# Hybrid layer stack with recurrence, pooling, attention, feed-forward and routed experts

A Trainium2 kernel in Tile, and a series of changes to it. Each change is traced through the code, then its result is given.

The kernel keeps 512 positions of width 1024 as eight chunks `xT` and passes them through a gated linear recurrence, feed-forward layers, windowed pooling, attention mixers and layers of sixteen routed experts. `Jobs` runs a list of closures in order: it loads weight pieces ahead into the twelve buffers of tag `slot`, splits some of them into a high and a low part, and releases each piece after its last job. TensorE forms products of the high and low parts (`mm3`) in one-bank accumulators, six of tag `acc` and two of tag `aux`, while ScalarE, VectorE and GpSimd normalise, gate and split the results into pages of tag `pg`, of which there are 42. The modulation vectors are columns of `mod[l]`, written four at a time by `mod_job` or two at a time by `modv_job`. The recorded reads and writes of each tile order the engines against each other.

## The inputs

The reference program's inputs, by name, type and shape:

~~~text
x: float32 [1, 512, 1024]
c: float32 [1, 1024]
w_mod: float32 [2, 1024, 6144]
b_mod: float32 [2, 6144]
norm_mix_g: float32 [2, 1024]
norm_ffn_g: float32 [2, 1024]
lru_w_y: float32 [1, 1024, 1024]
lru_b_y: float32 [1, 1024]
lru_w_in: float32 [1, 1024, 1024]
lru_b_in: float32 [1, 1024]
lru_conv_w: float32 [1, 4, 1024]
lru_conv_b: float32 [1, 1024]
lru_w_a: float32 [1, 4, 256, 256]
lru_b_a: float32 [1, 4, 256]
lru_w_x: float32 [1, 4, 256, 256]
lru_b_x: float32 [1, 4, 256]
lru_lambda: float32 [1, 1024]
lru_w_out: float32 [1, 1024, 1024]
lru_b_out: float32 [1, 1024]
pool_w: float32 [1, 4, 256, 256]
pool_scale: float32 [1, 1024]
ffn_w1: float32 [2, 1024, 4096]
ffn_w2: float32 [2, 4096, 1024]
final_norm_g: float32 [1024]
norm_mix_2: float32 [2, 1024]
w_in_2: float32 [2, 1024, 2336]
q_norm_a_2: float32 [2, 64]
k_norm_a_2: float32 [2, 64]
rpb_2: float32 [2, 6, 15, 31]
cq_norm_2: float32 [2, 256]
w_uq_2: float32 [2, 256, 576]
ckv_norm_2: float32 [2, 128]
w_ukv_2: float32 [2, 128, 768]
q_norm_b_2: float32 [2, 96]
k_norm_b_2: float32 [2, 96]
conv_w_2: float32 [2, 3, 256]
out_norm_2: float32 [2, 1024]
w_out_2: float32 [2, 1024, 1024]
norm_ffn_2: float32 [2, 1024]
w_router_2: float32 [2, 1024, 16]
b_router_2: float32 [2, 16]
w_gate_2: float32 [2, 16, 1024, 1024]
w_up_2: float32 [2, 16, 1024, 1024]
w_down_2: float32 [2, 16, 1024, 1024]
~~~

## The kernel

This version passes the check below. Parts that the changes do not touch are left out, as marked.

~~~python
from contextlib import ExitStack
import numpy as np
import concourse.bass as bass
import concourse.tile as tile
from concourse import mybir
from concourse._compat import with_exitstack
from concourse.masks import make_identity
F32 = mybir.dt.float32
F32R = mybir.dt.float32r
AF = mybir.ActivationFunctionType
ALU = mybir.AluOpType
AX = mybir.AxisListType
PSUM = bass.MemoryType.PSUM
MUL, ADD, SUB, MAX = ALU.mult, ALU.add, ALU.subtract, ALU.max
P = 128
S = 512
D = 1024
KC = 8
DEPTH = 2
EPS = 1e-6
POOL_WINDOWS = (2, 4, 8, 16)
NS = 12
NP = 42
NPAD = 4
VOFF, NV = {}, 0
# ... lines 26 to 32 left out
COFF, NCONST = {}, 0
# ... lines 34 to 36 left out
HA = 6
HD = 64
QK = 96
WIN0 = (0, 8, 24, 32)
NE = 16
MODV = ((0, 4), (0, 5), (0, 6), (0, 7), (1, 0), (1, 1))
NEG = np.float32(-1e30)
def _pieces(w):
    n = w.shape[1] // 256
    return np.ascontiguousarray(w.reshape(8, P, n, 256).transpose(2, 1, 0, 3)).reshape(n, P, 2048)
def prepare(inp):
# ... lines 48 to 50 left out
    o["vecs"] = np.ascontiguousarray(np.concatenate([
        a[k].reshape(-1, P).T for k in (
            "c", "norm_mix_g", "norm_ffn_g", "b_mod", "lru_b_y", "lru_b_in", "lru_conv_w", "lru_conv_b",
            "lru_b_a", "lru_b_x", "lru_lambda", "lru_b_out", "pool_scale", "final_norm_g", "norm_mix_2",
            "norm_ffn_2")] + [np.tile(a["q_norm_a_2"].T, (2, 1)), np.tile(a["k_norm_a_2"].T, (2, 1))] + [
# ... lines 56 to 98 left out
    r, cc = q // 16, q % 16
    kk = np.arange(256)
    ki, kj = kk // 32, kk % 32
    bias = np.empty((2, HA, 4, P, 256), np.float32)
    for b in range(4):
        c = 16 * b + cc
        j = WIN0[b] + kj
        lo = np.clip(c - 8, 0, 48)[:, None]
        ok = (j[None] >= lo) & (j[None] < lo + 16)
        ri = ki[None] - r[:, None] + 7
        ci = np.clip(j[None] - c[:, None] + 15, 0, 30)
# ... lines 110 to 112 left out
    for n in ("w_gate_2", "w_up_2", "w_down_2"):
        o[n] = a[n]
    return o
class Jobs:
    def __init__(self, load, load_pages, split, slots):
        self.load, self.load_pages, self.split_fn, self.slots = load, load_pages, split, slots
        self.spare, self.paged = [], {}
        self.jobs, self.pieces = [], []
        self.issued = self.held = self.extra = self.claim = 0
        self.reserve = 6
    def name(self, *pieces):
        self.pieces += pieces
        return list(range(len(self.pieces) - len(pieces), len(self.pieces)))
    def add(self, run, *pieces, ids=(), ahead=2):
        self.jobs.append((run, list(ids) + self.name(*pieces), ahead))
    def hold(self, ids):
        self.jobs[-1] += (set(ids),)
    def go(self):
        self.tiles, self.ready, self.done = {}, {}, set()
        self.splits = [i for i, p in enumerate(self.pieces) if p[1][:3] != "raw"]
        for run, ids, ahead, *hold in self.jobs:
            self.pump()
            got = [self.get(i) for i in ids]
            self.done.update(ids)
            self.ahead(ahead)
            self.pump()
            run(*got)
            for i in ids:
                if hold and i in hold[0]:
                    continue
                if self.pieces[i][1][:3] != "raw":
                    self.held -= 2
                    del self.ready[i]
                else:
                    if i in self.paged:
                        self.spare.append(self.paged.pop(i))
                    else:
                        self.held -= 1
                    del self.tiles[i]
            self.pump()
    def room(self):
        return self.slots - self.held - self.extra
    def issue(self):
        self.tiles[self.issued] = self.load(*self.pieces[self.issued])
        self.issued += 1
        self.held += 1
    def pump(self):
        while self.issued < len(self.pieces):
            keep = max(2, self.reserve - 2 * len(self.ready))
            if self.pieces[self.issued][1] == "raw0":
                keep = 2 * any(self.pieces[i][1][:3] != "raw" for i in self.tiles)
            if self.room() - self.claim > keep:
                self.issue()
            elif self.spare and self.pieces[self.issued][1] == "raw0":
                t = self.paged[self.issued] = self.tiles[self.issued] = self.spare.pop(0)
                self.load_pages(self.pieces[self.issued][0], t)
                self.issued += 1
            else:
                break
    def ahead(self, n):
        self.splits = [i for i in self.splits if i not in self.done]
        for i in self.splits[:n]:
            if i not in self.ready:
                if self.room() < max(0, i + 1 - self.issued) + 2:
                    break
                self.get(i)
    def get(self, i):
        while self.issued <= i:
            self.issue()
        if self.pieces[i][1][:3] != "raw":
            if i not in self.ready:
                self.ready[i] = self.split_fn(self.tiles.pop(i), self.pieces[i][1])
                self.held += 1
            return self.ready[i]
        return self.tiles[i]
class Side:
    def __init__(self):
        self.t, self.todo, self.limit = 0.0, [], 99
    def add(self, *steps, weight=1, wait=0.0):
        self.todo.append([list(steps), self.t + wait, weight, False])
    def emit(self):
        used = sum(x[2] for x in self.todo if x[3])
# ... lines 195 to 208 left out
    def tick(self, cost):
        self.t += cost
        while self.emit():
            pass
    def drain(self):
        while self.todo:
            if not self.emit():
                self.t += 0.1
@with_exitstack
def hybrid_stack_kernel(ctx: ExitStack, tc: tile.TileContext, A: dict, out: bass.AP, stop=None):
    nc = tc.nc
    ctx.enter_context(tc.manual_schedule())
    sb = ctx.enter_context(tc.tile_pool(name="sb", bufs=1))
    ps = ctx.enter_context(tc.tile_pool(name="ps", bufs=1, space=PSUM))
    dram = ctx.enter_context(tc.tile_pool(name="dram", bufs=1, space=bass.MemoryType.DRAM))
    def page(name, dt=F32):
        return sb.tile([P, S], dt, name=name, tag="pg", bufs=NP)
    def slot(name, shape, dt=F32):
        return sb.tile([P, *shape], dt, name=name, tag="slot", bufs=NS)
    def acc(name):
        return ps.tile([P, S], F32, name=name, tag="acc", bufs=6)
    def aux(name):
        return ps.tile([P, S], F32, name=name, tag="aux", bufs=2)
    def small(name, n, bufs=1):
        return sb.tile([P, n], F32, name=name, tag=name, bufs=bufs)
    def tiny(name, n):
        if n <= 24:
            return sb.tile([P, 24], F32, name=name, tag="tiny", bufs=40)[:, :n]
        return sb.tile([P, 64], F32, name=name, tag="tiny64", bufs=4)[:, :n]
    def pad(name):
        return sb.tile([P, 576], F32, name=name, tag="pad", bufs=NPAD)
    act = nc.scalar.activation
    def tt(o, a, b, op):
        nc.vector.tensor_tensor(o, a, b, op=op)
    def ts(o, a, s1, s2, op0, op1=None):
        if op1 is None:
            nc.vector.tensor_scalar(o, a, s1, None, op0=op0)
        else:
            nc.vector.tensor_scalar(o, a, s1, s2, op0=op0, op1=op1)
    def stt(o, a, s, b, op0, op1):
        nc.vector.scalar_tensor_tensor(o, a, s, b, op0=op0, op1=op1)
    def rsum(o, i, op=ADD, **kw):
        nc.vector.tensor_reduce(o, i, axis=AX.X, op=op, **kw)
    def f32(t):
        return t.bitcast(F32)
    def bc(ap, shape):
        return ap.to_broadcast(shape)
    def mm(o, l, r, start, stop):
        nc.tensor.matmul(o, lhsT=l, rhs=r, start=start, stop=stop)
    def mm3(o, lh, ll, rh, rl, start, stop):
        mm(o, lh, rh, start, False)
        mm(o, lh, rl, False, False)
        mm(o, ll, rh, False, stop)
    def transpose(o, i):
        n = i.shape[0]
        nc.tensor.transpose(o, i, ident[:n, :n])
    def split_page(src, name, eng=None):
        hi = page(name + "h", F32R)
        act(hi, src, AF.Copy)
        lo = page(name + "l", F32R)
        (eng or nc.vector).tensor_tensor(lo, src, f32(hi), op=SUB)
        return hi, lo
    def cut(c, n=P):
        return slice(c * n, (c + 1) * n)
# ... lines 273 to 275 left out
    consts, rows, crow = late[:, :NCONST], late[:, NCONST:], late[:, :D]
    def vec(name, i=0, n=1):
        o = VOFF[name] + i
        return vecs[:, o:o + n]
    def const(name, n):
        return consts[:, COFF[name]:COFF[name] + n]
    ident = small("ident", P)
# ... lines 283 to 298 left out
    def split(raw, kind):
        n = raw.shape[1]
        hi = slot("wh", [2048], F32R)[:, :n]
        lo = slot("wl", [2048], F32R)[:, :n]
        def part(c):
            act(hi[:, c], raw[:, c], AF.Copy)
            (nc.gpsimd if kind == "split_p" else nc.vector).tensor_tensor(lo[:, c], raw[:, c], f32(hi[:, c]), op=SUB)
# ... lines 306 to 312 left out
    def load_pages(ap, t):
        for kk in range(2):
            for h in range(2):
                nc.sync.dma_start(t[kk][h], ap[:, kk, cut(h, S)])
    def spare(n):
        return [[[page("rawp") if i < n else pad("rawp")[:, :S] for h in range(2)] for kk in range(2)]
                for i in range(n + 1)]
    J = Jobs(load, load_pages, split, NS)
    SD = Side()
    def dump():
        for k in range(KC):
            nc.sync.dma_start(out[k], xT[k])
# ... lines 325 to 330 left out
    cs = sb.tile([P, KC, 32], F32, name="cs")
# ... lines 332 to 335 left out
    def mod_fin(l, b, m):
# ... lines 337 to 341 left out
        tt(mod[l][:, 4 * b:4 * b + 4], r, vec("b_mod", 48 * l + 4 * b, 4), ADD)
    def mod_flush(keep=0):
        while len(mod_wait) > keep:
            mod_fin(*mod_wait.pop(0))
    def mod_ids(l, b):
        return J.name(*[(A["w_mod"][l, b, h], "raw0" if l and b > 2 else "raw") for h in range(2)])
    def mod_job(l, b, flush=False, ahead=2, ids=None):
        def run(*raws):
            pt = acc("modp")
            for h in range(2):
                r = raws[h].rearrange("p (k n) -> p k n", k=4)
                for j in range(4):
                    mm(pt[32 * j:32 * j + 32], cs[:, 4 * h + j], r[:, j], h == 0, h == 1)
            m = page("modsb")
            act(m, pt, AF.Copy)
            mod_wait.append((l, b, m))
            mod_flush(0 if flush else 1)
        J.add(run, ids=ids or mod_ids(l, b),
              ahead=0 if l == 0 and b < 4 else ahead)
    def cond_row():
        for h in range(2):
            pt = acc("crow")
            for k in range(4):
                d = sb.tile([P, P], F32, name="diag", tag="diag", bufs=4)
                ts(d, ident, cs[:, 4 * h + k, 0:1], None, MUL)
                mm(pt[:, cut(k)], ones, d, True, True)
            act(crow[:, cut(h, S)], pt, AF.Copy)
    def modv_job(l, b, h):
        def run(raw):
            r = tiny("modv", 2)
            for t in range(2):
                c = cut(t, D)
                nc.vector.scalar_tensor_tensor(raw[:, c], raw[:, c], 1.0, crow, op0=MUL, op1=MUL,
                                               accum_out=r[:, t:t + 1])
            o = 4 * b + 2 * h
            tt(mod[l][:, o:o + 2], r, vec("b_mod", 48 * l + o, 2), ADD)
        J.add(run, (A["w_modv"][MODV.index((l, b)), h], "raw"))
    sq_sum, sq_late = {}, []
    def sq_add(k, key="x", scale=1.0, eng=None):
        q = page("sq")
        act(q, xT[k], AF.Square, scale=scale)
        sq_late.append((key, q, eng or nc.vector))
        if len(sq_late) > 1:
            sq_flush(1)
    def sq_flush(keep=0):
        while len(sq_late) > keep:
            key, q, eng = sq_late.pop(0)
            if key in sq_sum:
                eng.tensor_tensor(sq_sum[key], sq_sum[key], q, op=ADD)
            else:
                sq_sum[key] = q
# ... lines 393 to 404 left out
    def norm_stats():
# ... lines 406 to 409 left out
        nrm["R"] = rsqrt_wide(pt, D)
    def gains(l, g, sc0, ks=(0, KC), v=None):
        v = tiny("gs", 8) if v is None else v
        a, b = ks
        stt(v[:, a:b], mod[l][:, sc0 + a:sc0 + b], 1.0, vec(g, 8 * l + a, b - a), ADD, MUL)
        return v
    def norm_mod(gs, sh, ks=range(KC)):
        prev = None
        for k in [*ks, None]:
            if k is not None:
                t = page("nt")
                stt(t, xT[k], gs[:, k:k + 1], nrm["R"], MUL, MUL)
                hi = page("hh", F32R)
                act(hi, t, AF.Identity, bias=sh[:, k:k + 1])
            if prev:
                q, u, h = prev
                lo = page("hl", F32R)
                stt(lo, u, sh[:, q:q + 1], f32(h), ADD, SUB)
                hin[q] = (h, lo)
            prev = (k, t, hi)
    def lin(ws, ins, evac, n0, order=range(KC), outer="k", part=(0, KC), pt=None):
        wv = [[x.rearrange("p (k n) -> p k n", k=KC) for x in w] for w in ws]
        pt = {} if pt is None else pt
        def step(j, i):
            k = order[i]
            if j not in pt:
                pt[j] = acc("lin")
            h, l = wv[j // 2]
            mm3(pt[j], h[:, k, cut(j % 2)], l[:, k, cut(j % 2)], *ins[k], i == 0, i == KC - 1)
        js = range(2 * len(ws))
        if outer == "k":
            for i in range(*part):
                for j in js:
                    step(j, i)
            if part[1] == KC:
                for j in js:
                    evac(n0 + j, pt[j])
        else:
            for j in js:
                for i in range(KC):
                    step(j, i)
                evac(n0 + j, pt[j])
                SD.tick(5.2)
    hin = [None] * KC
    ls4, nls4, hb_a, hb_x = (tiny("lsv", 8) for _ in range(4))
    def log_sigmoid():
        lam = vec("lam", 0, 8)
        e, m, d, s, s2, q = (tiny("lsg", 8) for _ in range(6))
        ts(q, lam, -1.0, None, MUL)
        tt(e, lam, q, ALU.min)
        act(m, e, AF.Exp)
        ts(d, m, 2.0, None, ADD)
        nc.vector.reciprocal(d, d)
        tt(s, m, d, MUL)
        tt(s2, s, s, MUL)
        ts(q, s2, 1.0 / 19.0, 1.0 / 17.0, MUL, ADD)
        for o in (15, 13, 11, 9, 7, 5, 3, 1):
            tt(q, q, s2, MUL)
            ts(q, q, 1.0 / o, None, ADD)
        tt(q, q, s, MUL)
        ts(e, lam, 0.0, None, ALU.min)
        stt(ls4, q, -2.0, e, MUL, ADD)
        ts(ls4, ls4, 4.0, None, MUL)
        ts(nls4, ls4, -1.0, None, MUL)
        ts(hb_a, vec("b_a", 0, 8), 0.5, None, MUL)
        ts(hb_x, vec("b_x", 0, 8), 0.5, None, MUL)
    nc.scalar.preload_act_table_set("natural_log_exp_and_others")
    cond_row()
    for k in range(KC):
        sq_add(k)
    sq_flush()
    norm_stats()
    xc, xcs, gr, gi, hs, pin = ([None] * KC for _ in range(6))
    xrs = {}
    def in_evac(n, pt):
        xr = xrs[n] = pad("xr")
        nc.gpsimd.memset(xr[:, 0:3], 0.0)
        act(xr[:, 3:3 + S], pt, AF.Identity, bias=vec("b_in", n))
        if n % 2:
            conv(n - 1)
            conv(n)
    def conv(n):
        xr = xrs.pop(n)
        t = page("xc")
        ts(t, xr[:, 3:3 + S], vec("conv_w", 24 + n), vec("conv_b", n), MUL, ADD)
        for k in range(3):
            stt(t, xr[:, k:k + S], vec("conv_w", 8 * k + n), t, MUL, ADD)
        xc[n] = t
    def xc_split(hd):
        for n in (2 * hd, 2 * hd + 1):
            xcs[n] = split_page(xc[n], "xc", nc.gpsimd)
    def gates(w, hd):
        wv = [x.rearrange("p (a k n) -> p a k n", a=2, k=2) for x in w]
        for j in range(2):
            n = 2 * hd + j
            for ax, lst, b in ((0, gr, hb_a), (1, gi, hb_x)):
                pt = acc("gate")
                for i in range(2):
                    mm3(pt, wv[0][:, ax, i, cut(j)], wv[1][:, ax, i, cut(j)], *xcs[2 * hd + i], i == 0, i == 1)
                t = page("gate")
                act(t, pt, AF.Tanh, scale=0.5, bias=b[:, n:n + 1])
                lst[n] = t
    def lru_chain(ns):
        aa = {}
        for n in ns:
            aa[n] = page("a")
            act(aa[n], gr[n], AF.Exp, scale=ls4[:, n:n + 1], bias=ls4[:, n:n + 1])
            act(gr[n], gr[n], AF.Tanh, scale=nls4[:, n:n + 1], bias=nls4[:, n:n + 1])
        for n in ns:
            q = page("a2")
            nc.gpsimd.tensor_tensor(q, aa[n], aa[n], op=MUL)
            stt(gi[n], gi[n], 1.0, xc[n], ADD, MUL)
            stt(gr[n], q, 1.0, gr[n], ADD, MUL)
        for n in ns:
            act(gr[n], gr[n], AF.Sqrt, scale=0.25)
        for n in ns:
            nc.gpsimd.tensor_tensor(gi[n], gi[n], gr[n], op=MUL)
            hs[n] = page("hs")
            nc.vector.tensor_tensor_scan(hs[n], aa[n], gi[n], 0.0, op0=MUL, op1=ADD)
    def wp(name, i, *l):
        return (A[name][(*l, i)] if l else A[name][i], "split")
    def in_job(n):
        J.add(lambda w: lin([w], hin, in_evac, 2 * n), wp("w_in1", n), ahead=3)
    def gate_job(n):
        def run(w):
            gates(w, n)
            lru_chain(range(2 * n, 2 * n + 2))
            if n < 3:
                xc_split(n + 1)
        J.add(run, (A["w_gate1"][n], "split_p"), ahead=3)
    def y_evac(n, pt):
        y = page("y")
        act(y, pt, AF.Gelu_apprx_tanh, bias=vec("b_y", n))
        tt(y, y, hs[n], MUL)
        pin[n] = split_page(y, "p")
    def y_job(n):
        J.add(lambda w: lin([w], hin, y_evac, 2 * n), wp("w_y", n), ahead=3)
    start_pt = {}
    def start_norm(half):
        gs = gains(0, "g_mix", 8, (4 * half, 4 * half + 4))
        if half == 0:
            norm_mod(gs, mod[0][:, 0:8], range(1))
            J.get(w0[0])
            norm_mod(gs, mod[0][:, 0:8], range(1, 4))
            late_split.pop()()
        else:
            norm_mod(gs, mod[0][:, 0:8], range(4, KC))
    def start(w, n, a, b):
        pt = start_pt.setdefault(n, {})
        lin([w], hin, in_evac, 2 * n, part=(a, b), pt=pt)
        if n == 1 and b == 2:
            late_split.pop()()
        if n == 1 and a == 2:
            log_sigmoid()
        if n == 1 and b == KC:
            xc_split(0)
    mod_job(0, 0)
    mod_job(0, 2, True)
    w0 = J.name((A["w_in1"][0], "split_h"))
    m1 = mod_ids(0, 1)
    w1 = J.name((A["w_in1"][1], "split_h"))
    m3 = mod_ids(0, 3)
    J.add(lambda: start_norm(0), ahead=0)
    J.add(lambda w: start(w, 0, 0, 4), ids=w0, ahead=1)
    J.hold(w0)
    mod_job(0, 1, ids=m1)
    mod_job(0, 3, ids=m3)
    J.add(lambda w: start(w, 1, 0, 2), ids=w1, ahead=0)
    J.hold(w1)
    J.add(lambda: (mod_flush(), start_norm(1)), ahead=0)
    J.add(lambda w: start(w, 1, 2, 4), ids=w1, ahead=0)
    J.hold(w1)
    J.add(lambda w: start(w, 0, 4, KC), ids=w0, ahead=0)
    J.add(lambda w: start(w, 1, 4, KC), ids=w1, ahead=3)
    gate_job(0)
    in_job(2)
    gate_job(1)
    in_job(3)
    gate_job(2)
    modv_job(0, 4, 0)
    y_job(0)
    modv_job(0, 4, 1)
    gate_job(3)
    y_job(1)
    modv_job(0, 5, 0)
    y_job(2)
    modv_job(0, 5, 1)
    y_job(3)
    def out_bias():
        mod_flush()
        nc.scalar.preload_act_table_set("natural_log_exp_and_others")
        gb = tiny("gb", 8)
        tt(gb, mod[0][:, 16:24], vec("b_out", 0, 8), MUL)
        for k in range(KC):
            act(xT[k], xT[k], AF.Identity, bias=gb[:, k:k + 1])
    def out_evac(n, pt):
        stt(xT[n], pt, mod[0][:, 16 + n:17 + n], xT[n], MUL, ADD)
        sq_add(n)
        if n == KC - 1:
            sq_flush()
    for n in range(4):
        J.add(lambda w, n=n: lin([w], pin, out_evac, 2 * n), wp("w_out1", n))
        if n == 0:
            J.jobs.insert(-1, (out_bias, [], 2))
        modv_job(0, 6 + n // 2, n % 2)
    u2 = [None] * KC
    def f1_evac(n, pt):
        r = page("r")
        act(r, pt, AF.Relu)
        stt(r, pt, 0.0, r, MAX, MUL)
        u2[n % KC] = split_page(r, "u")
    xg, xg_late = [None] * KC, []
    gx = tiny("gx", 8)
    def make_xg(k):
        hi = page("xgh", F32R)
        act(hi, xT[k], AF.Copy, scale=gx[:, k:k + 1])
        xg_late.append((k, hi))
        xg_flush(k < KC - 1)
    def xg_flush(keep):
        while len(xg_late) > keep:
            k, hi = xg_late.pop(0)
            lo = page("xgl", F32R)
            stt(lo, xT[k], gx[:, k:k + 1], f32(hi), MUL, SUB)
            xg[k] = (hi, lo)
    def late_consts():
        nc.gpsimd.dma_start(consts, A["consts"])
        nc.gpsimd.dma_start(rows, A["rows"])
    def ffn(l, ids):
        def first(w0, w1):
            mod_flush(1)
            gs = gains(l, "g_ffn", 32)
            norm_mod(gs, mod[l][:, 24:32])
            mod_flush()
            J.ahead(2)
            lin([w0, w1], hin, f1_evac, 0)
        def ev(n, pt, last):
            stt(xT[n], pt, mod[l][:, 40 + n:41 + n], xT[n], MUL, ADD)
            if last and l == 0:
                sq_add(n)
                if n == KC - 1:
                    sq_flush()
            elif last:
                if n == 0:
                    tt(gx, vec("g_fin", 0, 8), vec("g_mix2", 0, 8), MUL)
                make_xg(n)
                sq_add(n, eng=nc.gpsimd)
                sq_add(n, "g", vec("g_fin", n), nc.gpsimd)
        for g in range(4):
            if g == 0:
                J.add(first, ids=ids, ahead=0)
            for n in range(2 if g == 0 else 0, 4):
                J.add(lambda w, n=n: lin([w], hin, f1_evac, 2 * n), wp("w_ff1", 4 * g + n, l))
            if l == 0 and g == 3:
                J.add(late_consts, ahead=0)
            for n in range(4):
                if l == 0 and g in (1, 2) and n % 2:
                    modv_job(1, g - 1, n // 2)
                e = (lambda a, b, g=g: ev(a, b, g == 3))
                J.add(lambda w, n=n, e=e: lin([w], u2, e, 2 * n), wp("w_ff2", 4 * g + n, l))
    def ffn_ids(l):
        return J.name(*[(A["w_ff1"][l, n], "split_p") for n in range(2)])
    ids = ffn_ids(0)
    mod_job(0, 8, ahead=2)
    J.add(norm_stats, ahead=0)
    for b in (9, 10, 11):
        mod_job(0, b, ahead=0)
    if finish_at("lru"):
        return
    ffn(0, ids)
    if finish_at("ffn0"):
        return
    pool_ids = J.name((A["w_pool"], "split"))
    mod_job(1, 2, ahead=1)
    J.add(norm_stats, ahead=0)
    mod_job(1, 3, ahead=0)
    mod_job(1, 4, ahead=0)
    PD = 16
    hp, pl, ssm, pool_steps = [None] * KC, [None] * KC, {}, []
    def pool_in():
        mod_flush(1)
        gs = gains(1, "g_mix", 8)
        late = []
        J.extra += 5
# ... lines 693 to 702 left out
        at = [0]
        def window(k, eng):
            s, w = hp[k], 1
            while w < POOL_WINDOWS[k // 2]:
# ... lines 707 to 716 left out
            ssm[k] = s
        def low(keep):
            while len(late) > keep:
                q, o, hi = late.pop(0)
# ... lines 721 to 723 left out
        for k in far:
            window(k, nc.gpsimd)
        def finish(ks, keep):
            for k in ks:
                win, g = POOL_WINDOWS[k // 2], 16 * (k // 2)
# ... lines 729 to 739 left out
    POOL_MODS = ((5, 6), (7,), (8,), (9,), (), (10, 11))
    gp, pool_sq = tiny("gp", 8), []
    def pool_sum(keep):
        while len(pool_sq) > keep:
            first = "sum" not in nrm
# ... lines 745 to 748 left out
    def pool_out(g, last):
        def run(w):
            if g == 0:
                mod_flush(1)
                tt(gp, mod[1][:, 16:24], vec("pool_s", 0, 8), MUL)
            wv = [x.rearrange("p (g k n) -> p g k n", g=4, k=2) for x in w]
            for j in range(2):
                n = 2 * g + j
                pt = acc("pool")
                for i in range(2):
                    mm3(pt, wv[0][:, g, i, cut(j)], wv[1][:, g, i, cut(j)], *pl[2 * g + i], i == 0, i == 1)
                stt(xT[n], pt, gp[:, n:n + 1], xT[n], MUL, ADD)
                q = page("sq")
                act(q, xT[n], AF.Square)
                pool_sq.append(q)
            pool_sum(0 if last else 2)
            if last:
                J.extra -= 5
# ... lines 767 to 787 left out
    WARM = 11
    UNITS = "bbbbabbabbabbabbaa"
# ... lines 790 to 798 left out
    def diag(col):
        d = sb.tile([P, P], F32, name="diag", tag="diag", bufs=4)
        ts(d, ident, col, None, MUL)
        return d
# ... lines 803 to 807 left out
    def diags(col):
        return [diag(col[:, c:c + 1]) for c in range(4)]
# ... lines 810 to 815 left out
    def heads(x):
        return x.rearrange("p (h n) -> p h n", h=HA)
    def per_chunk(x):
        return x.rearrange("p (c h) -> p c h", c=4)
    def rope(x3, c, n):
# ... lines 821 to 826 left out
        t = [sb.tile([P, 96], F32, name="rope", tag="rope", bufs=4)[:, :16 * n].rearrange("p (h n) -> p h n", h=n)
# ... lines 828 to 835 left out
    def mixer(l):
        M = {}
        def scales():
# ... lines 839 to 841 left out
            R = rsqrt_cols(v, 4)
            if l == 0:
# ... lines 844 to 851 left out
                R = Rt
# ... lines 853 to 863 left out
        def scale_x():
            pw = wide(M.pop("dR0"))
            M["R0w"] = page("R0w")
            act(M["R0w"], pw, AF.Copy)
        def scale_x1(k):
            stt(xT[k], xT[k], vec("g_fin", k), M["R0w"], MUL, MUL)
            if k == KC - 1:
                del M["R0w"]
        def tok_group(tag, n, done, start=None, after=None):
            pts = []
            cost = 3 * n / 2400
            def half(h):
                def run(w):
                    if h == 0:
                        pts.extend(acc("tg") for _ in range(4))
                        if start:
                            start()
                    wh, wl = (x.rearrange("p (k n) -> p k n", k=4) for x in w)
                    def step(c, k):
                        mm3(pts[c][:, :n], xg[k][0][:, cut(c)], xg[k][1][:, cut(c)], wh[:, k % 4], wl[:, k % 4],
                            k == 0, k == KC - 1)
                    if h == 0:
                        for k in range(4):
                            for c in range(4):
                                step(c, k)
                            SD.tick(4 * cost)
                    else:
                        for c in range(4):
                            for k in range(4, KC):
                                step(c, k)
                            done(c, pts[c])
                            pts[c] = None
                            SD.tick(4 * cost)
                            if after:
                                after(c)
# ... lines 899 to 955 left out
        def head_T(which, h):
            return HT[which][:QK, h] if h < 4 else HT[2][:QK, 2 * which + h - 4]
# ... lines 958 to 1053 left out
        def qa_gain():
            g = M["ga"] = tiny("ga", 1)
            tt(g, vec("q_a", l), vec("k_a", l), MUL)
            ts(g, g, HD ** -0.5, None, MUL)
        vwin = [None] * 2
        def v_done(c, pt):
            if c == 0:
                M["vd"] = dram.tile([S, 384], F32, name=f"vd{l}")
# ... lines 1062 to 1093 left out
        def norm_add(key, ch0, i, y, n=2):
# ... lines 1095 to 1100 left out
            def total():
# ... lines 1102 to 1104 left out
                R = rsqrt_wide(pt, n * P)
# ... lines 1106 to 1164 left out
        def fetch_bias(g, i):
            for e in range(2):
                t = M["bias", ("a", g, i), e] = page("nab")
                nc.sync.dma_start(t, A["na_bias"][l, g, i, e])
# ... lines 1169 to 1243 left out
        def wo_evac(n, pt):
            tt(xT[n], pt, xT[n], ADD)
            sq_add(n)
            SD.add((lambda: router_mm(n), 0.8, 0.0), wait=6.5)
# ... lines 1248 to 1260 left out
        def w_out(ws, n0, mid=None):
            wv = [[x.rearrange("p (k n) -> p k n", k=KC) for x in w] for w in ws]
            js = range(2 * len(ws))
            pts = {}
            def step(j, q):
                k = order[q]
                if j not in pts:
                    pts[j] = acc("lin")
                h, lo = wv[j // 2]
                mm3(pts[j], h[:, k, cut(j % 2)], lo[:, k, cut(j % 2)], *mixed[k], q == 0, q == KC - 1)
            if mid:
                for q in range(5):
                    for j in js:
                        step(j, q)
                    SD.tick(0.65 * len(js))
                    if q < 3:
                        beat(len(units) + q)
                mid()
            for j in js:
                for q in range(5 if mid else 0, KC):
                    step(j, q)
                wo_evac(n0 + j, pts[j])
                SD.tick(0.65 * (3 if mid else KC))
        def moe_prep():
            SD.drain()
            mixed[:] = [None] * KC
            J.spare = spare(4)
            J.pump()
            sq_flush()
            v = tiny("v1", 4)
            ts(v, ssum_cols("x"), 1.0 / D, EPS, MUL, ADD)
            R = rsqrt_cols(v, 4)
            af = M["aff"] = tiny("aff", 64)
            a3 = per_chunk(af)
            def b4(x):
                return bc(x[:, :, None], [P, 4, NE])
            tt(a3, per_chunk(lg.pop("p")[:, :64]), b4(R), MUL)
            tt(a3, a3, bc(rows[:, None, 208 * l + 192:208 * l + 208], [P, 4, NE]), ADD)
            mx = tiny("amx", 4)
            rsum(mx, a3, op=MAX)
            tt(a3, a3, b4(mx), SUB)
            act(af, af, AF.Exp)
            rsum(mx, a3)
            nc.vector.reciprocal(mx, mx)
            tt(a3, a3, b4(mx), MUL)
            pt2 = acc("affT")
            for c in range(4):
                transpose(pt2[:16, cut(c)], a3[:, c])
            for n in range(KC):
                x_T(n)
            warm = aux("warm")
            for n in range(WARM):
                mm(warm, ones, xT[n % KC], True, True)
            w = page("affw")[:16]
            V = M["V"] = sb.tile([P, 4, NE, 4], F32, name="V", tag="V", bufs=1)
            one = page("one")[:16]
            nc.gpsimd.memset(one, 1.0)
            nc.gpsimd.memset(V[:, :, :, 3], 0.0)
            nc.gpsimd.tensor_copy(V[:, :, :, 0], b4(R))
            nc.gpsimd.tensor_tensor(V[:, :, :, 1], a3, b4(R), op=MUL)
            nc.gpsimd.tensor_copy(V[:, :, :, 2], b4(const("tok", 4)))
            for i in range(8):
                m8 = sb.tile([P, 8], F32, name="m8", tag="m8", bufs=2)
                v = w if i else pt2[:16]
                nc.vector.max(m8[:16], v)
                nc.vector.match_replace(out=w, in_to_replace=m8[:16], in_values=v, imm_value=-1.0)
            mk = page("mk")[:16]
            ts(mk, w, 0.0, None, ALU.is_lt)
            nc.vector.tensor_tensor_scan(w, one, mk, 0.0, op0=MUL, op1=ADD)
            tt(w, w, mk, MUL)
            pt3 = acc("slT")
            for c in range(4):
                transpose(pt3[:, 16 * c:16 * c + 16], w[:, cut(c)])
            sl = M["slot"] = tiny("slot", 64)
            nc.vector.tensor_copy(sl, pt3[:, :64])
        sel, xs, scal = {}, {}, {}
        def sel_first():
            t = page("sel0")
            sel[-1] = [t[:, cut(c, 64)] for c in range(4)]
            tt(t[:, :256].rearrange("p (c s) -> p c s", c=4), bc(per_chunk(M["slot"])[:, :, 0:1], [P, 4, 64]),
               bc(const("slots", 64)[:, None, :], [P, 4, 64]), ALU.is_equal)
        def sel_all(q):
            tp = [page("sel") for _ in range(2)]
            t = sel[q] = [tp[c // 2][:, cut(c % 2, 256)] for c in range(4)]
            s3 = per_chunk(M["slot"])
            for c in range(4):
                tt(t[c].rearrange("p (e s) -> p e s", e=4), bc(s3[:, c, 4 * q:4 * q + 4, None], [P, 4, 64]),
                   bc(const("slots", 64)[:, None, :], [P, 4, 64]), ALU.is_equal)
        def gather(q, ks, t, a, b):
            if q not in xs:
                J.claim, J.extra = int(q == 0), min(2, q + 1)
                xs[q] = slot("xs", [KC, 256])
            x = xs[q][:, :, a:b]
            for k in ks:
                pt = acc("gath")[:, :b - a]
                for c in range(4):
                    mm(pt, xt[k][:, cut(c)], t[c][:, a:b], c == 0, c == 3)
                if k % 2:
                    act(x[:, k], pt, AF.Copy, scale=vec("g_ffn2", 8 * l + k))
                else:
                    ts(x[:, k], pt, vec("g_ffn2", 8 * l + k), None, MUL)
        def slot_scalars(q):
            t = sel.pop(q) if q else sel[q]
            pt = aux("scal")
            for e in range(4):
                for h in range(2):
                    for c in range(4):
                        mm(pt[cut(h, 64), 4 * e:4 * e + 4], t[c][:, cut(e, 64)], M["V"][:, c, 4 * q + e],
                           c == 0, c == 3)
            scal[q] = tiny("scal", 16)
            nc.vector.tensor_copy(scal[q], pt[:, :16])
        E = [{} for _ in range(NE)]
        def halves(raw):
            if isinstance(raw, list):
                return raw
            return [[raw[:, cut(2 * kk + h, 512)] for h in range(2)] for kk in range(2)]
        def expert_in(e, key):
            def run(*raws):
                pt = E[e][key] = acc("e" + key)
                J.claim += e == 0 and key == "g"
                x, el = (xs[e // 4], e % 4) if e else (xs[-1], 0)
                for i, raw in enumerate(raws):
                    if e == NE - 1 and key == "u" and i:
                        scatter(e - 1, (2 * i - 2, 2 * i - 1))
                    if e == 0 and key == "g" and i < 3:
                        gather(-1, (2 * i + 2, 2 * i + 3), sel[-1], 0, 64)
                    r = halves(raw)
                    for kk in range(2):
                        k = 2 * i + kk
                        for h in range(2):
                            mm(pt[cut(h, 64)], x[:, k, cut(el, 64)], r[kk][h], k == 0, k == KC - 1)
                if key == "u":
                    if e % 4 == 3:
                        del xs[e // 4]
                    if e == 0:
                        del xs[-1]
            return run
        def expert_mid(e):
            if e % 4 == 0:
                slot_scalars(e // 4)
            s = scal[e // 4][:, 4 * (e % 4):4 * (e % 4) + 4]
            g = E[e]["m"] = page("eg")
            act(g, E[e].pop("g"), AF.Silu, scale=s[:, 0:1])
            stt(g, E[e].pop("u"), s[:, 1:2], g, MUL, MUL)
            if e == NE - 1 and l == 0:
                nc.scalar.preload_act_table_set("natural_log_exp_and_others")
                nc.vector.tensor_copy(gx, vec("g_mix2", 8, 8))
            E[e]["T"] = page("selT", F32R)
            ts(E[e]["T"], const("toks", 512), s[:, 2:3], None, ALU.is_equal)
        def expert_T(e):
            g = E[e].pop("m")
# ... lines 1412 to 1416 left out
        def expert_out(e):
            def run(*raws):
                pt = acc("ey")
                hid = E[e].pop("h")
                for i, raw in enumerate(raws):
                    r = halves(raw)
                    for kk in range(2):
                        f = 2 * i + kk
                        o = (f % 4) * P + 64 * (f // 4)
                        for h in range(2):
                            mm(pt[cut(h, 64)], hid[:, o:o + 64], r[kk][h], f == 0, f == KC - 1)
                E[e]["y"] = split_page(pt, "ey")
            return run
        def scatter(e, ns=range(KC)):
            (yh, yl), t = E[e]["y"], E[e]["T"]
            if ns[-1] == KC - 1:
                E[e].clear()
            for n in ns:
                r = cut(n // 4, 64)
                pt = acc("scat")
                mm(pt, yh[r, cut(n % 4)], t[r], True, False)
                mm(pt, yl[r, cut(n % 4)], t[r], False, True)
                tt(xT[n], pt, xT[n], ADD)
                if e == NE - 1:
                    if l == 0:
                        make_xg(n)
                        sq_add(n, eng=nc.gpsimd)
                    else:
                        nc.sync.dma_start(out[n], xT[n])
# ... lines 1446 to 1457 left out
        for which, i in (("c", 2), ("h", 0), ("b", 1)):
            first = which == "c"
            def run(w, *raw, which=which):
                if raw:
                    up_start(raw[0])
                lin([w], xg, conv_evac(which), 0, outer="j")
# ... lines 1464 to 1469 left out
        def mla_done():
            J.held -= 1
            del J.tiles[mla_ids[0]]
        J.add(mla_done, ahead=1)
        def k_start():
            J.claim, J.extra = 0, J.extra + 2
            fetch_v()
# ... lines 1477 to 1484 left out
        def attn_start():
            for k in range(KC):
                xg[k] = None
            J.reserve = 3
        J.add(attn_start, ahead=0)
        for j in range(early, len(UNITS)):
            J.add(lambda j=j: beat(j), ahead=2 * (j % 4 == 2))
        def wo_first(w0, w1):
            def mid():
                SD.drain()
                vwin[:] = [None] * 2
                HT.clear()
                M["v"] = None
                J.extra, J.claim = 0, 0
                J.ahead(3)
            w_out([w0, w1], 0, mid)
        J.add(wo_first, ids=wo_ids[:2], ahead=1)
        J.add(lambda w: w_out([w], 4), ids=wo_ids[2:3], ahead=1)
        J.add(lambda w: w_out([w], 6), ids=wo_ids[3:4], ahead=0)
        if stop == f"mix{l}":
            J.add(lambda: SD.drain(), ahead=0)
            return
        J.add(moe_prep, ahead=0)
        def ex(name, e):
            return [(A[name][l, e, cut(i, 256)].rearrange("(k p) f -> p k f", p=P), "raw0") for i in range(4)]
        def first_in():
            sel_first()
            xs[-1] = page("xs0").rearrange("p (k s) -> p k s", k=KC)
            gather(-1, (0, 1), sel[-1], 0, 64)
            sel_all(0)
        def rest(q, ks, a=0, b=256):
            if q and ks[0] == 0:
                sel_all(q)
            gather(q, ks, sel[q], a, b)
            if q == 0:
                sel.pop(-1, None)
                if ks[-1] == KC - 1 and a == P:
                    del sel[0]
        J.add(first_in, ahead=0)
        def down(e):
            J.add(expert_out(e), *ex("w_down_2", e), ahead=0)
        GATHERS = {(0, 1): (0, range(KC), 64, 128), (1, 0): (0, range(3), 128), (1, 1): (0, range(3, 6), 128),
                   (1, 2): (0, range(6, KC), 128)}
        for q in range(1, 4):
            for i, at in enumerate(((-2, 1), (-2, 2), (-1, 1), (-1, 2))):
                GATHERS[4 * q + at[0], at[1]] = q, (2 * i, 2 * i + 1)
        def gathers(e, at):
            if (e, at) in GATHERS:
                J.add(lambda g=GATHERS[e, at]: rest(*g), ahead=0)
        for e in range(NE):
            J.add(expert_in(e, "g"), *ex("w_gate_2", e), ahead=0)
# ... lines 1536 to 1566 left out
_OUT = (KC, P, S)
def kernel(**inputs):
# ... lines 1569 to 1572 left out
    for name, a in prepare(inputs).items():
        arrays[f"in_{name}_dram"] = a
        args[name] = nc.dram_tensor(
            f"in_{name}_dram", a.shape, mybir.dt.from_np(a.dtype), kind="ExternalInput").ap()
    o = nc.dram_tensor("out_0_dram", _OUT, F32, kind="ExternalOutput").ap()
# ... lines 1578 to 1583 left out
~~~

## The check

Each version is built for the chip and then run in the instruction-level simulator with its race detector on. The run must end, and the outputs must be finite and agree with the reference within bounds. A version can fail by a data race (a PSUM bank conflict among them), a semaphore race, a deadlock, NaN or inf, wrong values, a read of memory that it has not written, or a refusal by the build. The simulator fills memory that was never written with NaN and refuses most reads of bytes that still belong to an earlier tile. Tile gives a tile its slot at its first write; tiles of one tag take their slots in the order in which the code first writes them, while other ready work may be reordered; a deadlock over slots is found when the kernel is built.

## Change 1, to the kernel above

~~~diff
--- before.py
+++ after.py
@@ -495,9 +495,7 @@
         for k in range(3):
             stt(t, xr[:, k:k + S], vec("conv_w", 8 * k + n), t, MUL, ADD)
         xc[n] = t
-    def xc_split(hd):
-        for n in (2 * hd, 2 * hd + 1):
-            xcs[n] = split_page(xc[n], "xc", nc.gpsimd)
+        xcs[n] = split_page(t, "xc")
     def gates(w, hd):
         wv = [x.rearrange("p (a k n) -> p a k n", a=2, k=2) for x in w]
         for j in range(2):
@@ -529,71 +527,45 @@
     def wp(name, i, *l):
         return (A[name][(*l, i)] if l else A[name][i], "split")
     def in_job(n):
-        J.add(lambda w: lin([w], hin, in_evac, 2 * n), wp("w_in1", n), ahead=3)
+        J.add(lambda w: lin([w], hin, in_evac, 2 * n), wp("w_in1", n))
     def gate_job(n):
         def run(w):
             gates(w, n)
             lru_chain(range(2 * n, 2 * n + 2))
-            if n < 3:
-                xc_split(n + 1)
-        J.add(run, (A["w_gate1"][n], "split_p"), ahead=3)
+        J.add(run, wp("w_gate1", n))
     def y_evac(n, pt):
         y = page("y")
         act(y, pt, AF.Gelu_apprx_tanh, bias=vec("b_y", n))
         tt(y, y, hs[n], MUL)
         pin[n] = split_page(y, "p")
     def y_job(n):
-        J.add(lambda w: lin([w], hin, y_evac, 2 * n), wp("w_y", n), ahead=3)
+        J.add(lambda w: lin([w], hin, y_evac, 2 * n), wp("w_y", n))
     start_pt = {}
-    def start_norm(half):
-        gs = gains(0, "g_mix", 8, (4 * half, 4 * half + 4))
-        if half == 0:
-            norm_mod(gs, mod[0][:, 0:8], range(1))
-            J.get(w0[0])
-            norm_mod(gs, mod[0][:, 0:8], range(1, 4))
-            late_split.pop()()
-        else:
-            norm_mod(gs, mod[0][:, 0:8], range(4, KC))
-    def start(w, n, a, b):
-        pt = start_pt.setdefault(n, {})
-        lin([w], hin, in_evac, 2 * n, part=(a, b), pt=pt)
-        if n == 1 and b == 2:
-            late_split.pop()()
-        if n == 1 and a == 2:
+    def start(w0, w1, half):
+        gs = gains(0, "g_mix", 8)
+        norm_mod(gs, mod[0][:, 0:8], range(4 * half, 4 * half + 4))
+        lin([w0, w1], hin, in_evac, 0, part=(4 * half, 4 * half + 4), pt=start_pt)
+        if not half:
             log_sigmoid()
-        if n == 1 and b == KC:
-            xc_split(0)
     mod_job(0, 0)
     mod_job(0, 2, True)
-    w0 = J.name((A["w_in1"][0], "split_h"))
-    m1 = mod_ids(0, 1)
-    w1 = J.name((A["w_in1"][1], "split_h"))
-    m3 = mod_ids(0, 3)
-    J.add(lambda: start_norm(0), ahead=0)
-    J.add(lambda w: start(w, 0, 0, 4), ids=w0, ahead=1)
-    J.hold(w0)
-    mod_job(0, 1, ids=m1)
-    mod_job(0, 3, ids=m3)
-    J.add(lambda w: start(w, 1, 0, 2), ids=w1, ahead=0)
-    J.hold(w1)
-    J.add(lambda: (mod_flush(), start_norm(1)), ahead=0)
-    J.add(lambda w: start(w, 1, 2, 4), ids=w1, ahead=0)
-    J.hold(w1)
-    J.add(lambda w: start(w, 0, 4, KC), ids=w0, ahead=0)
-    J.add(lambda w: start(w, 1, 4, KC), ids=w1, ahead=3)
+    ids = J.name(wp("w_in1", 0), wp("w_in1", 1))
+    J.add(lambda w0, w1: start(w0, w1, 0), ids=ids, ahead=0)
+    J.hold(ids)
+    mod_job(0, 1)
+    mod_job(0, 3, True)
+    J.add(lambda w0, w1: start(w0, w1, 1), ids=ids, ahead=1)
     gate_job(0)
     in_job(2)
     gate_job(1)
     in_job(3)
     gate_job(2)
-    modv_job(0, 4, 0)
     y_job(0)
-    modv_job(0, 4, 1)
     gate_job(3)
     y_job(1)
-    modv_job(0, 5, 0)
+    mod_job(0, 4)
     y_job(2)
-    modv_job(0, 5, 1)
+    mod_job(0, 5)
     y_job(3)
     def out_bias():
         mod_flush()
@@ -605,8 +577,6 @@
     def out_evac(n, pt):
         stt(xT[n], pt, mod[0][:, 16 + n:17 + n], xT[n], MUL, ADD)
         sq_add(n)
-        if n == KC - 1:
-            sq_flush()
     for n in range(4):
         J.add(lambda w, n=n: lin([w], pin, out_evac, 2 * n), wp("w_out1", n))
         if n == 0:
~~~

The change merges the opening projection jobs into a two-part `start`, splits `xc` inside `conv`, computes modulation blocks 4 and 5 with `mod_job`, and drops `sq_flush` from `out_evac`. Two things are to be checked: whether the accumulators in `start_pt` stay intact across the `mod_job` calls between the halves, and whether `sq_sum` includes the square of `xT[7]` when `norm_stats` reads it.

`lin([w0, w1], ...)` opens four `acc` tiles in `start_pt`, each 512 fp32 wide, one 2 KiB bank. The two `mod_job` calls between the halves add one `acc("modp")` each, and 4 + 2 fits `bufs=6`. The Trainium skill (PSUM) says that a first matmul clears written-bits in its own bank only, so the four sums survive. `sq_add` flushes with `sq_flush(1)`, which leaves the square of `xT[7]` in `sq_late` after `out_evac`; the `norm_stats` concerned is queued behind the `w_out1` jobs, and an earlier job already breaks.

That job is `start(w0, w1, 0)`. Before it, `mod_job(0, 0)` and `mod_job(0, 2, True)` write columns 0:4 and 8:12 of `mod[0]`. `gains(0, "g_mix", 8)` takes the default `ks=(0, KC)` and reads columns 8:16 in one `stt`. Columns 12:16 belong to `mod_job(0, 3, True)`, queued after this job, so half of the operand is unwritten.

This read breaks only the check's rule: a chip would leave the surplus gains unused, since `norm_mod` reads `gs` columns 0 to 3 here and half 1 recomputes them.

Verdict: it reads memory that it has not written, or goes out of bounds.

Result: the version read memory that it had not written, or went out of bounds.

~~~text
RuntimeError: Attempt to read data for sbuf tensor mod0_96 (id: 20) accessed memory that's partially uninitialized
~~~

## Change 2, to the kernel above

~~~diff
--- before.py
+++ after.py
@@ -611,59 +611,44 @@
         J.add(lambda w, n=n: lin([w], pin, out_evac, 2 * n), wp("w_out1", n))
         if n == 0:
             J.jobs.insert(-1, (out_bias, [], 2))
-        modv_job(0, 6 + n // 2, n % 2)
     u2 = [None] * KC
     def f1_evac(n, pt):
         r = page("r")
         act(r, pt, AF.Relu)
         stt(r, pt, 0.0, r, MAX, MUL)
         u2[n % KC] = split_page(r, "u")
-    xg, xg_late = [None] * KC, []
+    xg = [None] * KC
     gx = tiny("gx", 8)
     def make_xg(k):
         hi = page("xgh", F32R)
         act(hi, xT[k], AF.Copy, scale=gx[:, k:k + 1])
-        xg_late.append((k, hi))
-        xg_flush(k < KC - 1)
-    def xg_flush(keep):
-        while len(xg_late) > keep:
-            k, hi = xg_late.pop(0)
-            lo = page("xgl", F32R)
-            stt(lo, xT[k], gx[:, k:k + 1], f32(hi), MUL, SUB)
-            xg[k] = (hi, lo)
-    def late_consts():
-        nc.gpsimd.dma_start(consts, A["consts"])
-        nc.gpsimd.dma_start(rows, A["rows"])
+        lo = page("xgl", F32R)
+        stt(lo, xT[k], gx[:, k:k + 1], f32(hi), MUL, SUB)
+        xg[k] = (hi, lo)
     def ffn(l, ids):
         def first(w0, w1):
-            mod_flush(1)
             gs = gains(l, "g_ffn", 32)
             norm_mod(gs, mod[l][:, 24:32])
             mod_flush()
-            J.ahead(2)
             lin([w0, w1], hin, f1_evac, 0)
         def ev(n, pt, last):
             stt(xT[n], pt, mod[l][:, 40 + n:41 + n], xT[n], MUL, ADD)
             if last and l == 0:
                 sq_add(n)
-                if n == KC - 1:
-                    sq_flush()
             elif last:
                 if n == 0:
                     tt(gx, vec("g_fin", 0, 8), vec("g_mix2", 0, 8), MUL)
                 make_xg(n)
-                sq_add(n, eng=nc.gpsimd)
-                sq_add(n, "g", vec("g_fin", n), nc.gpsimd)
+                sq_add(n)
+                sq_add(n, "g", vec("g_fin", n))
         for g in range(4):
             if g == 0:
-                J.add(first, ids=ids, ahead=0)
+                J.add(first, ids=ids)
             for n in range(2 if g == 0 else 0, 4):
                 J.add(lambda w, n=n: lin([w], hin, f1_evac, 2 * n), wp("w_ff1", 4 * g + n, l))
-            if l == 0 and g == 3:
-                J.add(late_consts, ahead=0)
+            if l == 0 and g in (1, 2):
+                mod_job(1, g - 1, g == 2)
             for n in range(4):
-                if l == 0 and g in (1, 2) and n % 2:
-                    modv_job(1, g - 1, n // 2)
                 e = (lambda a, b, g=g: ev(a, b, g == 3))
                 J.add(lambda w, n=n, e=e: lin([w], u2, e, 2 * n), wp("w_ff2", 4 * g + n, l))
     def ffn_ids(l):
~~~

The change removes several `modv_job` calls, `late_consts` and some deferred flushes, makes `make_xg` compute both parts at once, and uses `mod_job` for layer 1's first blocks. Two things are to be checked: whether `mod[0][:, 24:32]` is written before `norm_mod` reads it in `first`, and whether `consts` and `rows` hold their loaded values before the mixer and expert code read them.

The jobs ahead of `ffn(0, ids)` fill `mod[0]` in blocks of four columns: `mod_job` for blocks 0, 2, 1 and 3, `modv_job` for 4 and 5, then `mod_job` for 8 to 11. Columns 24:32 are blocks 6 and 7, whose writer was the deleted `modv_job(0, 6 + n // 2, n % 2)`.

In `first`, `gains(l, "g_ffn", 32)` reads columns 32:40. It needs no `mod_flush(1)` ahead of it, because each `mod_job` already flushes all but the newest block: 8, 9 and 10 are written and only 11 waits. `norm_mod(gs, mod[l][:, 24:32])` then issues `act(hi, t, AF.Identity, bias=sh[:, k:k + 1])` with k = 0. Its bias is column 24, which has not been written.

The deleted `late_consts` is a second fault. It carried the DMAs of `A["consts"]` and `A["rows"]` into `late`, whose first 1024 columns hold `crow`. `moe_prep` then reads `rows` and `const("tok", 4)` without those loads. The expert code comes after layer 1's feed-forward part, so column 24 of `mod[0]` is met first.

Verdict: it reads memory that it has not written, or goes out of bounds.

Result: the version read memory that it had not written, or went out of bounds.

~~~text
RuntimeError: Attempt to read data for sbuf tensor mod0_96 (id: 20) accessed memory that's uninitialized
~~~

## Change 3, to the kernel above

~~~diff
--- before.py
+++ after.py
@@ -1523,8 +1523,8 @@
         J.add(first_in, ahead=0)
         def down(e):
             J.add(expert_out(e), *ex("w_down_2", e), ahead=0)
-        GATHERS = {(0, 1): (0, range(KC), 64, 128), (1, 0): (0, range(3), 128), (1, 1): (0, range(3, 6), 128),
-                   (1, 2): (0, range(6, KC), 128)}
+        GATHERS = {(0, 1): (0, range(2), P), (1, 0): (0, range(2, 4), P), (1, 1): (0, range(4, 6), P),
+                   (1, 2): (0, range(6, KC), P)}
         for q in range(1, 4):
             for i, at in enumerate(((-2, 1), (-2, 2), (-1, 1), (-1, 2))):
                 GATHERS[4 * q + at[0], at[1]] = q, (2 * i, 2 * i + 1)
~~~

The change replaces the first four `GATHERS` entries, so that each gathers two chunks of `xs[0]` over columns `P` to 256. Two things are to be checked: whether all columns of `xs[0]` that `expert_in` reads for experts 1 to 3 are written before those reads, and whether `rest` drops `sel[-1]` and `sel[0]` only after their last use.

`first_in` and `expert_in(0, "g")` gather 64 columns for expert 0 into `xs[-1]`. Experts 1, 2 and 3 read `xs[0]`, columns 64:128, 128:192 and 192:256 of all eight chunks. The four new entries cover chunks 0 to 7 in pairs, each with `a` equal to `P` and the default `b=256`, so `x = xs[q][:, :, a:b]` is columns 128:256 every time. The replaced `(0, range(KC), 64, 128)` was the entry for 64:128.

`rest` pops `sel[-1]` at entry (0, 1); its readers, `first_in` and `expert_in(0, "g")`, are added ahead of every `gathers` call. `del sel[0]` needs `ks[-1] == KC - 1` and `a == P`, which only (1, 2) meets, the same key as in the kernel above.

The fault is in `expert_in(1, "g")`. Its first matmul takes `x[:, k, cut(el, 64)]` with k = 0 and el = 1, columns 64:128, which were not gathered. The `slot` buffers have carried weight tiles, so these bytes still belong to an earlier tile and the read is refused. A chip would multiply stale weights as expert 1's tokens.

Verdict: it reads memory that it has not written, or goes out of bounds.

Result: the version read memory that it had not written, or went out of bounds.

~~~text
RuntimeError: Attempt to read data for sbuf tensor xs_9246 (id: 1347) accessed memory that's potentially conflicting with
  - raw_8810 (line 227, id: 1281)
~~~
